# A change to a kernel

A Trainium2 kernel in raw Bass. Each change is traced through the code before it is run; then its result is given, and at the end why.

## The inputs

From the reference program:

~~~python
D_MODEL = 1024
BATCH = 1
SEQ = 256
DEPTH = 1
DEC_BATCH = 8
DEC_SEQ = 4
PAST_LEN = 2048
PAGE_SIZE = 128
A_HEADS = 8
A_HEAD_DIM = 64
A_WIDTH = A_HEADS * A_HEAD_DIM
DILATED = ((128, 1), (512, 4), (2048, 16))
WIN_MAX = max(w for w, _ in DILATED)
QB = 128
POOL_WINDOWS = (2, 4, 8, 16)
POOL_GROUPS = len(POOL_WINDOWS)
B_WIDTH = D_MODEL - A_WIDTH
POOL_GROUP_DIM = B_WIDTH // POOL_GROUPS
POOL_STATE = max(POOL_WINDOWS) - 1
MIX_IN = 3 * A_WIDTH + B_WIDTH
MIX_OUT = A_WIDTH + B_WIDTH
N_MEM = 256
X_HEADS = 4
X_HEAD_DIM = D_MODEL // X_HEADS
X_WIDTH = X_HEADS * X_HEAD_DIM
N_EXPERTS = 32
TOP_K = 4
D_FF = D_MODEL
SWIGLU_LIMIT = 7.0
SWIGLU_ALPHA = 1.702
MOE_BLOCK = 128
N_BUCKETS = 32
REL_MAX_DIST = WIN_MAX
RMS_EPS = 1e-6
NEG = -1e30
kernel_name = 'hybrid_dilated_pool_moe_decode_step'
_drawn_inputs = setup_inputs
def setup_inputs(seed: int = 0) -> dict:
    key = jax.random.key(seed)
    ks = iter(jax.random.split(key, 32))
    def nrm(shape, scale=1.0):
        return jax.random.normal(next(ks), shape, jnp.float32) * scale
    def gain(shape):
        return 1.0 + nrm(shape, 0.05)
    lb = min(WIN_MAX, PAST_LEN)
    return {
        'x_prompt': nrm((BATCH, SEQ, D_MODEL)),
        'x_sample': nrm((DEC_BATCH, DEC_SEQ, D_MODEL)),
        'cache_k_win': nrm((DEPTH, DEC_BATCH, lb, A_HEADS, A_HEAD_DIM)),
        'cache_v_win': nrm((DEPTH, DEC_BATCH, lb, A_HEADS, A_HEAD_DIM)),
        'state_pool': nrm((DEPTH, DEC_BATCH, POOL_STATE, B_WIDTH)),
        'cache_mem_k': nrm((DEPTH, DEC_BATCH, N_MEM, X_HEADS, X_HEAD_DIM)),
        'cache_mem_v': nrm((DEPTH, DEC_BATCH, N_MEM, X_HEADS, X_HEAD_DIM)),
        'mem_prompt': nrm((BATCH, N_MEM, D_MODEL)),
        'rel_bias': nrm((N_BUCKETS, A_HEADS), 0.5),
        'g_mix': gain((DEPTH, D_MODEL)),
        'w_in': nrm((DEPTH, D_MODEL, MIX_IN), D_MODEL ** -0.5),
        'w_pool': nrm((DEPTH, POOL_GROUPS, POOL_GROUP_DIM, POOL_GROUP_DIM), POOL_GROUP_DIM ** -0.5),
        'pool_scale': gain((DEPTH, B_WIDTH)),
        'w_out': nrm((DEPTH, MIX_OUT, D_MODEL), MIX_OUT ** -0.5),
        'g_mem': gain((DEPTH, D_MODEL)),
        'g_x': gain((DEPTH, D_MODEL)),
        'w_xq': nrm((DEPTH, D_MODEL, X_WIDTH), D_MODEL ** -0.5),
        'w_xk': nrm((DEPTH, D_MODEL, X_WIDTH), D_MODEL ** -0.5),
        'w_xv': nrm((DEPTH, D_MODEL, X_WIDTH), D_MODEL ** -0.5),
        'w_xo': nrm((DEPTH, X_WIDTH, D_MODEL), X_WIDTH ** -0.5),
        'g_ff': gain((DEPTH, D_MODEL)),
        'w_router': nrm((DEPTH, D_MODEL, N_EXPERTS), D_MODEL ** -0.5),
        'b_router': nrm((DEPTH, N_EXPERTS), 0.01),
        'w_gate_up': nrm((DEPTH, N_EXPERTS, D_MODEL, 2 * D_FF), D_MODEL ** -0.5),
        'b_gate_up': nrm((DEPTH, N_EXPERTS, 2 * D_FF), 0.01),
        'w_down': nrm((DEPTH, N_EXPERTS, D_FF, D_MODEL), D_FF ** -0.5),
        'b_down': nrm((DEPTH, N_EXPERTS, D_MODEL), 0.01),
        'g_final': gain((D_MODEL,)),
    }
def setup_inputs(seed=0):
    import zlib
    import numpy as np
    out = dict(_drawn_inputs(seed))
    spreads = {}
    factors = {'g_x': 3.142, 'b_gate_up': 8.0, 'b_down': 8.0}
    for name, (base, spread) in spreads.items():
        noise = np.random.default_rng([zlib.crc32(name.encode()), seed]).standard_normal(out[name].shape)
        drawn = base * np.exp(spread * noise) if base else spread * noise
        out[name] = __import__('jax').numpy.asarray(drawn.astype(out[name].dtype))
    for name, factor in factors.items():
        out[name] = (out[name] * factor).astype(out[name].dtype)
    return out
~~~

## The kernel

This version passes the check below. Parts that the changes do not touch are left out, as marked.

~~~python
import math
from contextlib import ExitStack
import concourse.bass as bass
import numpy as np
from concourse import mybir
P = 128
D = 1024
KC = D // P
SEQ, DEC_B, DEC_T = 256, 8, 4
NS = DEC_B * DEC_T
T = SEQ + NS
TOK = [(0, P), (P, P), (SEQ, NS)]
PAST = 2048
HEADS, HD = 8, 64
AW = HEADS * HD
NMEM, XH, XHD = 256, 4, 256
POOLW = (2, 4, 8, 16)
STATE = max(POOLW) - 1
# ... lines 19 to 25 left out
NEG = -1e30
EPS = 1e-6
BUCKETS = 32
TOEP = 384
# ... lines 30 to 41 left out
def constants():
# ... lines 43 to 45 left out
    toep = bias_rows(dist, np.where(ok, np.log(np.maximum(count, 1)), NEG))
# ... lines 47 to 79 left out
def build(nc, i, o):
# ... lines 81 to 84 left out
    with ctx:
        def sb(name, shape, dt=f32):
            return ctx.enter_context(nc.sbuf_tensor(name, shape, dt))
        def sem(name):
            return ctx.enter_context(nc.semaphore(name))
# ... lines 90 to 93 left out
        hn = sb("hn", [P, 3, D])
# ... lines 95 to 97 left out
        mv = sb("mv", [P, 2, D])
        att = sb("att", [P, 10112])
        scr = sb("scr", [P, 2048])
        ident = sb("ident", [P, P])
        iota = sb("iota", [P, 2 * CAP])
        ones = sb("ones", [P, P])
# ... lines 104 to 106 left out
        eps = sb("eps", [P, 1])
# ... lines 108 to 111 left out
        slimf = slim[:, :, :].rearrange("p k n -> p (k n)")
# ... lines 113 to 122 left out
        qkvn = att[:, 0:4608].rearrange("p (c t n) -> p c t n", c=3, n=AW)
        qT = att[:, 4608:5760].rearrange("p (c n) -> p c n", n=T)
        kT = att[:, 5760:6912].rearrange("p (c n) -> p c n", n=T)
        UP = STATE + SEQ
        uP = att[:, 6912:6912 + 4 * UP].rearrange("p (g n) -> p g n", n=UP)
        bias = att[:, 8000:10048].rearrange("p (h n) -> p h n", n=SEQ)
        mvf = mv[:, :, :].rearrange("p t n -> p (t n)")
        dT = mvf[:, 0:1152].rearrange("p (g n) -> p g n", n=T)
        US = STATE + DEC_T
        uS = mvf[:, 1152:1152 + 4 * DEC_B * US].rearrange("p (g b n) -> p g b n", b=DEC_B, n=US)
        unew = mvf[:, 1760:1888].rearrange("p (g n) -> p g n", n=NS)
# ... lines 134 to 139 stand in the diff
        wpool = scr[:, 1536:2048].rearrange("p (g n) -> p g n", n=P)
        sum_p = [scr[:, 0:UP], scr[:, UP:2 * UP]]
        sum_s = [scr[:, 600 + 152 * s:600 + 152 * s + 152].rearrange("p (b n) -> p b n", n=US) for s in range(2)]
        lg = [scr[:, 512 * s:512 * s + 512].rearrange("p (h n) -> p h n", n=NMEM) for s in range(2)]
        pT = [scr[:, 1024 + 512 * s:1536 + 512 * s].rearrange("p (c n) -> p c n", n=P) for s in range(2)]
        toep_sb = att[0:HEADS, 8000:8000 + TOEP]
        anti = hn[:, 2, 788:788 + P]
        S_ = [small[:, 128 * s:128 * s + 96].rearrange("p (k t h) -> p k t h", k=3, t=DEC_T) for s in range(2)]
        bs = att[:, 10048:10048 + 64]
        bsw = sb("bsw", [P, 3, DEC_T, HEADS])
        bfr = sb("bfr", [NS, DEC_B, DEC_T, HEADS])
# ... lines 151 to 159 left out
        stat = small[:, 384:440]
# ... lines 161 to 204 left out
        rest = scr[:, D:2 * D]
        MROWS = [P, P, 3 * NS]
        TURN = 7
        bank = [ctx.enter_context(nc.psum_tensor(f"bank{b}", [P, 512], f32)) for b in range(8)]
        sx_bank = bank[7]
        jobs = []
        def add(*name):
            jobs.append(name)
# ... lines 213 to 223 stand in the diff
        for c in range(3):
            add("qkv", 1, c)
        for t in range(DEC_T):
            add("qb", 0, t)
# ... lines 228 to 270 left out
        for kind, n in CROSS:
# ... lines 272 to 295 left out
        def take(pe, *name):
            b, use = place(name)
            if use:
                pe.wait_ge(bank_free[b], use)
            return bank[b], bank_full[b]
        def product(eng, *name):
            b, use = place(name)
            eng.wait_ge(bank_full[b], use + 1)
            return bank[b], bank_free[b]
# ... lines 305 to 307 left out
        loaded = {}
        def load(eng, name, out, in_):
            eng.dma_start(out, in_).then_inc(loaded[name], 16)
        for n in ("x0", "x1", "x2", "rel", "cbias", "cfresh", "cfirst", "ident", "before", "iota", "gcol", "wr",
                  "state", "wpool", "pscale", "toep", "mem", "expert", "diag", "xdiag", "braw0", "braw1", "braw2", "brow", "bdn",
                  "gfin", "anti"):
            loaded[n] = sem(f"loaded_{n}")
# ... lines 315 to 326 left out
        toep_out = sem("toep_out")
        consts = sem("consts")
        cleared = sem("cleared")
# ... lines 330 to 335 stand in the diff
        scaled = sem("scaled")
        scored = sem("scored")
        gmax = sem("gmax")
# ... lines 339 to 357 left out
        stored = {n: sem(f"stored_{n}") for n in ("copies", "kv", "pool", "mk", "mv", "y")}
        dve_done = sem("dve_done")
        act_done = sem("act_done")
# ... lines 361 to 377 left out
        for b in range(DEC_B):
            for src, dst in (("cache_k_win", "k_win_sample"), ("cache_v_win", "v_win_sample")):
                for h in range(2):
                    pieces.append(tuple(ap.rearrange("s h d -> (s h d)").rearrange("(c j a n) -> c a j n", c=2, a=16, j=8)[h]
                                        for ap in (o[dst][0, b, 0:KEEP], i[src][0, b, DEC_T:PAST])))
# ... lines 383 to 385 left out
        SLIM = ["w_xk", "w_xv", "w_out", "w_xq", "w_xo"]
        LEAVES = [0, 4, 1, 5, 2, 6, 3, 7]
        SLIM_LAST = [("mk", 1, 1), ("mv", 1, 1), ("out", 2), ("xq", 7), None]
# ... lines 389 to 403 stand in the diff
            load(sp, "wpool", wpool, i["w_pool"][0].rearrange("g c e -> c g e"))
            load(sp, "pscale", pscale[:, :], i["pool_scale_col"])
            load(sp, "iota", iota[:, :], i["c_iota"])
# ... lines 407 to 423 left out
                for r in range(3):
                    sp.dma_start(dst[r:P:4, 4:8, :], far[r]).then_inc(s, 16)
            sp.wait_ge(cleared, 1)
            window(kfirst, i["cache_k_win"], 0, k_in[0])
            b, use = place(("tr1", 2, 1))
            sp.wait_ge(bank_full[b], use + 1)
            load(sp, "mem", hn[:, 0:2, :], i["mem_prompt"][0].rearrange("(p t) d -> p t d", p=P))
            load(sp, "diag", own, i["c_diag"])
            load(sp, "anti", anti, i["c_anti"])
            copy(COPIES.pop(0))
            sp.wait_ge(toep_out, 16)
            skew = bass.AP(toep_dram.tensor, 0, [[1, P], [TOEP, HEADS], [1, SEQ]])
            load(sp, "toep", bias, skew)
# ... lines 437 to 495 left out
            sp.wait_ge(stored["mv"], 16)
# ... lines 497 to 536 left out
        def _(pool):
            step = [0]
            def link(ins):
                step[0] += 1
                ins.then_inc(pool_done, 1)
                pool.wait_ge(pool_done, step[0])
            nc.gpsimd.memset(ones[:, :], 1.0).then_inc(consts, 1)
            nc.gpsimd.memset(kfirst[:, 4:8, :], 0.0).then_inc(cleared, 1)
            pool.dma_start(o["pool_sample"][0, :, 0:STATE - DEC_T, :], i["state_pool"][0, :, DEC_T:STATE, :]).then_inc(stored["pool"], 16)
# ... lines 546 to 551 left out
            pool.dma_start(o["pool_prompt"][0, 0], pool_rows[0:STATE, 0:512]).then_inc(stored["pool"], 16)
            read_out(pool, "uts")
            pool.dma_start(o["pool_sample"][0, :, STATE - DEC_T:STATE, :], pool_rows[:, 512:1024]).then_inc(stored["pool"], 16)
            for b in range(DEC_B):
                pool.wait_ge(scored, b + 1)
                nc.gpsimd.partition_all_reduce(gm, mx, P, bass.bass_isa.ReduceOp.max).then_inc(gmax, 1)
                if b == 0:
                    for c, (kp, ks) in ((1, ("k_win_prompt", "k_win_sample")), (2, ("v_win_prompt", "v_win_sample"))):
                        read_out(pool, "qkv", 0, c), read_out(pool, "qkv", 1, c), read_out(pool, "qkv", 2)
                        pool.dma_start(o[kp][0, 0].rearrange("(t p) h d -> p t (h d)", p=P), qkvn[:, c, 0:2, :]).then_inc(stored["kv"], 16)
                        pool.dma_start(o[ks][0, :, KEEP:PAST].rearrange("b t h d -> b t (h d)"),
                                       qkvn[0:NS, c, 2, :]).then_inc(stored["kv"], 16)
                pool.wait_ge(zpart, b + 1)
                nc.gpsimd.partition_all_reduce(zz, zs, P, bass.bass_isa.ReduceOp.add).then_inc(zall, 1)
                if b in (3, 4):
                    if b == 3:
# ... lines 568 to 570 left out
                        pool.dma_start(o["mem_k_prompt"][0, 0].rearrange("(p t) h d -> p t (h d)", p=P),
                                       hn[:, 0:2, :]).then_inc(stored["mk"], 16)
# ... lines 573 to 575 left out
            pool.dma_start(o["mem_v_prompt"][0, 0].rearrange("(p t) h d -> p t (h d)", p=P), mv[:, :, :]).then_inc(stored["mv"], 16)
            for s in range(3):
                pool.wait_ge(loaded[f"braw{s}"], 16)
# ... lines 579 to 582 left out
            for s in (1, 2):
                link(nc.gpsimd.tensor_copy(parts[32 * s:32 * s + 32, :], braw[32 * s:32 * s + 32, :]))
            link(nc.gpsimd.tensor_tensor(braw[64:96, :], braw[64:96, :], parts[64:96, :], ALU.subtract))
            nc.gpsimd.tensor_copy(parts[64:96, :], braw[64:96, :]).then_inc(parts_in, 1)
# ... lines 587 to 593 stand in the diff
            link(nc.gpsimd.tensor_tensor(rest, rest, hparts[0][:, 1, :], ALU.subtract))
            link(nc.gpsimd.tensor_copy(hparts[0][:, 2, :], rest))
            pool.wait_ge(tall, 1)
            pool.wait_ge(stored["mv"], 16)
            link(nc.gpsimd.tensor_copy(hparts2, hn[0:96, 2, :]))
            for s in (1, 2):
                r = slice(NS * s, NS * s + NS)
                link(nc.gpsimd.tensor_tensor(hn[r, 2, :], hn[r, 2, :], hparts2[r, :], ALU.subtract))
                link(nc.gpsimd.tensor_copy(hparts2[r, :], hn[r, 2, :]))
# ... lines 603 to 609 stand in the diff
                c = slice(512 * h, 512 * h + 512)
                link(nc.gpsimd.tensor_copy(hparts[1][:, 0, c], hn[:, 1, c]))
                link(nc.gpsimd.tensor_tensor(rest[:, c], hn[:, 1, c], hparts[1][:, 0, c], ALU.subtract))
                link(nc.gpsimd.tensor_copy(hparts[1][:, 1, c], rest[:, c]))
# ... lines 614 to 619 left out
            pool.wait_ge(stored["mv"], 16)
        @block.scalar
        def _(act):
            A = nc.scalar.activation
            step = [0]
            def link(ins):
                step[0] += 1
                ins.then_inc(act_done, 1)
                act.wait_ge(act_done, step[0])
            def root(col, n, src, junk, wait_eps=False):
# ... lines 630 to 650 stand in the diff
                for s in range(4):
                    ins = A(win[32 * s:32 * s + 32, 8, :], win[96:128, s, :], ACT.Copy)
                ins.then_inc(done, 1)
            def late_keys(b):
# ... lines 655 to 659 left out
            def turned_in(t):
                t0, n = TOK[t]
                for name, dst in (("trq", qT), ("trk", kT)):
                    ps, s = product(act, name, t)
                    A(dst[:, :, t0:t0 + n], ps[:, :].rearrange("p (c n) -> p c n", n=P)[:, :, 0:n], ACT.Copy).then_inc(s, 1)
# ... lines 665 to 669 left out
            for c in range(3):
                ins = A(qkvn[0:NS, c, 2, :], ps[NS * c:NS * c + NS, :], ACT.Copy, scale=HD ** -0.5 if c == 0 else 1.0)
            ins.then_inc(s, 1)
            ps, s = product(act, "utp")
            A(pool_rows[0:STATE, 0:512], ps[0:STATE, :], ACT.Copy).then_inc(s, 1)
            ps, s = product(act, "uts")
            A(pool_rows[:, 512:1024], ps[0:NS, :], ACT.Copy).then_inc(s, 1)
            turned_in(2), turned_in(0)
            act.wait_ge(loaded["pscale"], 16)
# ... lines 679 to 687 stand in the diff
                nk = P * (UNITS[u][1] + 1)
                act.wait_ge(summed, 2 * u + 2)
                for h in range(2):
                    A(lg[u % 2][:, h, 0:nk], lg[u % 2][:, h, 0:nk], ACT.Exp, bias=stat[:, 8 + 4 * (u % 2) + h:9 + 4 * (u % 2) + h],
                      accum_out=stat[:, 10 + 4 * (u % 2) + h:11 + 4 * (u % 2) + h]).then_inc(expd, 1)
            def unit_pt(u):
                w = 2 * P * (UNITS[u][1] + 1)
                ps, s = product(act, "pt", u)
                A(pT[u % 2].rearrange("p c n -> p (c n)")[:, 0:w], ps[:, 0:w], ACT.Copy).then_inc(s, 1)
            def unit_out(u):
                hp, qt = UNITS[u]
                ps, s = product(act, "o", u)
                A(tb[:, hp, P * qt:P * qt + P], ps[:, 0:P], ACT.Copy).then_inc(s, 1)
            def fill(name):
                kind, t, h = name
                ps, s = product(act, *name)
                if kind == "trm":
                    for c in range(4):
                        ins = A(ta[:, 4 * h + c, P * t:P * t + P], ps[:, P * c:P * c + P], ACT.Copy,
# ... lines 707 to 717 stand in the diff
            def sample_out(b):
                ps, s = product(act, "pvt", b)
                c0 = SEQ + DEC_T * b
# ... lines 721 to 726 stand in the diff
            for b in range(1, DEC_B):
                unit_pt(b - 1)
                if b >= 2:
                    sample_out(b - 2)
# ... lines 731 to 753 left out
            def keys_in(b):
                for m in range(2):
                    ps, s = product(act, "trck", b, m, 0)
                    A(ktm[b % 2][:, 0:4, P * m:P * m + P], ps[:, :].rearrange("p (c n) -> p c n", n=P), ACT.Copy).then_inc(s, 1)
            act.wait_ge(stored["kv"], 64)
            keys_in(0), keys_in(1)
            for c in range(8):
                ps, s = product(act, "xq", c)
                A(tb[:, c, :], ps[:, 0:T], ACT.Copy, scale=XHD ** -0.5).then_inc(s, 1)
            def prompt_exp(u):
                act.wait_ge(summed, 17 + u)
                ps, _ = product(act, "xs", u)
                A(lg[u % 2][:, 0, :], ps[:, 0:256], ACT.Exp, bias=stat[:, 8 + 4 * (u % 2):9 + 4 * (u % 2)],
                  accum_out=stat[:, 10 + 4 * (u % 2):11 + 4 * (u % 2)]).then_inc(expd, 1)
                b_, _ = place(("xs", u))
                A(lg[u % 2][:, 1, :], ps[:, 256:512], ACT.Exp, bias=stat[:, 9 + 4 * (u % 2):10 + 4 * (u % 2)],
                  accum_out=stat[:, 11 + 4 * (u % 2):12 + 4 * (u % 2)]).then_inc(bank_free[b_], 1)
            def prompt_pt(u):
                ps, s = product(act, "xpt", u)
                A(pT[u % 2].rearrange("p c n -> p (c n)"), ps[:, :], ACT.Copy).then_inc(s, 1)
            def prompt_out(u):
                hp, qt = XUNITS[u]
                ps, s = product(act, "xo_", u)
                A(ta[:, 4 * hp:4 * hp + 4, P * qt:P * qt + P], ps[:, :].rearrange("p (c n) -> p c n", n=P), ACT.Copy).then_inc(s, 1)
            for kind, n in CROSS:
# ... lines 779 to 783 left out
                elif kind == "xpt":
                    if n == 2:
                        act.wait_ge(xmax_in, 1)
                        A(px, sx_bank[:, 0:NMEM], ACT.Exp, bias=stat[:, 40:41], accum_out=stat[:, 41:42]).then_inc(xexp, 1)
# ... lines 788 to 797 left out
            for g in range(2):
                ps, s = product(act, "pvxt", g)
                A(ta[:, :, SEQ + 16 * g:SEQ + 16 * g + 16], ps[:, 0:128].rearrange("p (c n) -> p c n", n=16), ACT.Copy).then_inc(s, 1)
            for t in ROUTED:
                n = TOK[t][1]
                for part in ([("xo", t, 0), ("xo", t, 1)] if t < 2 else [("xo", 2)]):
# ... lines 804 to 810 stand in the diff
            act.wait_ge(toph, 1)
            for t, (t0, n) in enumerate(TOK):
                A(gate[0:n, t, :], top[0:n, t, 0:4], ACT.Exp, bias=stat[0:n, 20 + t:21 + t], accum_out=stat[0:n, 24 + t:25 + t]).then_inc(gexp, 1)
            act.wait_ge(gt_full, 1)
            A(gT, bank_b[0:EXPERTS, 0:T], ACT.Copy).then_inc(gt_in, 1)
            act.wait_ge(most_in, 1)
            crowd = act.value_load(most[0:1, 0:1], min_val=0, max_val=T)
            act.sem_inc(y_read, 1)
            def step_(n, i, pair):
                act.wait_ge(gc_in, n + 1)
                A(sg, gc, ACT.Sigmoid, scale=1.702).then_inc(sg_in, 1)
                if i % 2:
                    act.wait_ge(back_full, pair + 1)
                    A(back[i // 2], bank_b[:, 0:T], ACT.Copy).then_inc(back_in, 1)
                act.wait_ge(at_full, n + 1)
                A(aT.rearrange("p j h n -> p (j h n)"), bank_t[:, :], ACT.Copy).then_inc(at_in, 1)
# ... lines 827 to 844 left out
        def _(dve):
            V = nc.vector
            step = [0]
            def link(ins):
                step[0] += 1
                ins.then_inc(dve_done, 1)
                dve.wait_ge(dve_done, step[0])
            def inverse_root(col, n, count):
                dve.wait_ge(squares, count)
                r, v, w = stat[0:n, col:col + 1], meansq[0:n, col:col + 1], meansq[0:n, 40:41]
                V.tensor_scalar(v, v, 1.0 / D, EPS, ALU.mult, ALU.add)
                link(V.reciprocal(r, r))
                link(V.tensor_tensor(w, r, r, ALU.mult))
                link(V.tensor_tensor(w, w, v, ALU.mult))
                link(V.tensor_scalar(w, w, -0.5, 1.5, ALU.mult, ALU.add))
                link(V.tensor_tensor(r, r, w, ALU.mult))
            def norm(col, n, src, dst, count):
                inverse_root(col, n, count)
                V.tensor_scalar(dst, src, stat[0:n, col:col + 1], None, ALU.mult).then_inc(normed, 1)
            def norm_turned(t, n, count):
                norm(16 + t, n, x[0:n, t, :].rearrange("n (p k) -> n k p", k=KC), hn[0:n, t, :].rearrange("n (k p) -> n k p", p=P), count)
            def gained(name, dst, col, tiles=(0, 1, 2)):
                for t in tiles:
                    t0, n = TOK[t]
                    for h in range(2):
                        ps, s = product(dve, name, t, h)
                        V.tensor_tensor(dst[:, 4 * h:4 * h + 4, t0:t0 + n], ps[:, :].rearrange("p (c n) -> p c n", n=P)[:, :, 0:n],
                                        col[:, 4 * h:4 * h + 4].unsqueeze(2).broadcast_to([P, 4, n]), ALU.mult).then_inc(s, 1)
            V.memset(eps[:, :], EPS).then_inc(consts, 1)
# ... lines 874 to 891 stand in the diff
            read_out(dve, "state")
            for g, w in enumerate(POOLW):
                sp_, ss_ = uP[:, g, :], uS[:, g]
                m, turn = 1, 0
                while m < w:
                    dp, dss = sum_p[turn], sum_s[turn]
                    V.tensor_tensor(dp[:, 2 * m - 1:UP], sp_[:, 2 * m - 1:UP], sp_[:, m - 1:UP - m], ALU.add)
                    link(V.tensor_tensor(dss[:, :, 2 * m - 1:US], ss_[:, :, 2 * m - 1:US], ss_[:, :, m - 1:US - m], ALU.add))
# ... lines 900 to 907 left out
                dve.sem_inc(pooled, 1)
# ... lines 909 to 918 left out
            def logits(u):
# ... lines 920 to 924 left out
                for h in range(2):
                    ps, s = product(dve, "s", u, h)
                    V.tensor_tensor(lg[u % 2][:, h, 0:nk], ps[:, 0:nk], bias[:, 2 * hp + h, SEQ - nk:SEQ], ALU.add).then_inc(s, 1)
                for h in range(2):
                    read_out(dve, "s", u, h)
                    c = 8 + 4 * (u % 2) + h
                    V.tensor_reduce(stat[:, c:c + 1], lg[u % 2][:, h, 0:nk], AX.X, ALU.max, negate=True).then_inc(summed, 1)
            def share(u, n, nk):
                c = 10 + 4 * (u % 2)
                link(V.reciprocal(stat[:, c:c + 2], stat[:, c:c + 2]))
                V.tensor_tensor(lg[u % 2][:, :, 0:nk], lg[u % 2][:, :, 0:nk],
                                stat[:, c:c + 2].unsqueeze(2).broadcast_to([P, 2, nk]), ALU.mult).then_inc(scaled, 1)
            def shift(b):
# ... lines 938 to 943 left out
                dve.sem_inc(shifted, 1)
# ... lines 945 to 947 left out
            def shares(b):
                dve.wait_ge(zall, b + 1)
                link(V.reciprocal(zz, zz))
                V.tensor_tensor(pr[:, :, :, :].rearrange("p k t h -> p k (t h)"), pr[:, :, :, :].rearrange("p k t h -> p k (t h)"),
                                zz.unsqueeze(1).broadcast_to([P, 4, 32]), ALU.mult).then_inc(prob, 1)
            def keep(b):
# ... lines 954 to 956 left out
                else:
                    dve.wait_ge(loaded["diag"], 16)
                ps, s = product(dve, "pv", b)
                V.tensor_tensor(kept, ps[:, :], own[:, 0:AW], ALU.mult).then_inc(s, 1)
            def row(b, t):
# ... lines 962 to 965 left out
                V.tensor_tensor(pd[:, 2, :], kw[:, 8, :], ps[:, :], ALU.mult).then_inc(s, 1)
                read_out(dve, "qb", b, t)
                link(V.tensor_reduce(S_[b % 2][:, :, t, :], pd.rearrange("p k (h d) -> p k h d", d=HD), AX.X, ALU.add))
            def largest_score(b):
                s = S_[b % 2]
                link(V.tensor_tensor(s, s, bsw[:, :, :, :], ALU.add))
                link(V.tensor_reduce(mx, s.rearrange("p k t h -> p (t h) k"), AX.X, ALU.max))
                V.tensor_tensor(mx[0:NS, :], mx[0:NS, :], bfr[:, b, :, :].rearrange("p t h -> p (t h)"), ALU.max).then_inc(scored, 1)
            for h in range(2):
# ... lines 975 to 980 stand in the diff
                row(0, t)
# ... lines 982 to 989 stand in the diff
                dve.wait_ge(bank_full[b_], use + 1)
            logits(0)
            for b in range(1, DEC_B):
# ... lines 993 to 996 left out
                for t in range(DEC_T):
# ... lines 998 to 1041 left out
            for c in range(8):
                read_out(dve, "xq", c)
                V.tensor_copy(qm[:, QB * c:QB * c + QB].rearrange("p (b n) -> p b n", b=DEC_B)[:, :, 0:DEC_T],
                              tb[:, c, SEQ:T].rearrange("p (b t) -> p b t", t=DEC_T)).then_inc(qm_in, 1)
            def xmax(u):
# ... lines 1047 to 1051 left out
                V.tensor_reduce(stat[:, c:c + 2], ps[:, :].rearrange("p (h n) -> p h n", n=NMEM), AX.X, ALU.max, negate=True).then_inc(summed, 1)
# ... lines 1053 to 1065 left out
            V.tensor_reduce(stat[:, 40:41], sx_bank[:, 0:NMEM], AX.X, ALU.max, negate=True).then_inc(xmax_in, 1)
# ... lines 1067 to 1069 left out
            V.tensor_scalar(px, px, stat[:, 41:42], None, ALU.mult).then_inc(xprob, 1)
            V.memset(pxT.rearrange("p m b n -> p (m b n)"), 0.0).then_inc(xprob, 1)
            xshare(3)
            dve.wait_ge(loaded["xdiag"], 16)
            for g in range(2):
                for h in range(2):
                    ps, s = product(dve, "pvx", g, h)
                    V.tensor_tensor(xkept[g][:, 512 * h:512 * h + 512], ps[:, :], xown[:, 512 * h:512 * h + 512], ALU.mult).then_inc(s, 1)
# ... lines 1078 to 1097 left out
            dve.wait_ge(loaded["iota"], 16)
# ... lines 1099 to 1123 left out
            dve.sem_inc(s, 1)
            dve.sem_inc(most_in, 1)
            def evac_xe(half, buf, bk=bank_x):
                V.tensor_tensor(xe[buf][:, 4 * half:4 * half + 4, :], bk[:, :].rearrange("p (k n) -> p k n", n=2 * CAP),
                                gff[:, 4 * half:4 * half + 4].unsqueeze(2).broadcast_to([P, 4, 2 * CAP]), ALU.mult).then_inc(xe_in, 1)
            dve.wait_ge(loaded["expert"], 16)
            V.tensor_scalar(pick, ones[0:96, 0:CAP], expert1[:, 0:1], None, ALU.mult).then_inc(pick_in, 1)
# ... lines 1131 to 1137 left out
            dve.sem_inc(toph, 1)
# ... lines 1139 to 1150 left out
            dve.sem_inc(z_read, 1)
            def add_back(pair, q, last=False):
# ... lines 1153 to 1164 left out
                if last and q in (1, 2, 4):
                    dve.wait_ge(z_read, 5 * (pair + 1) + q + 2)
                    dve.sem_inc(xsum, 1)
            def step_(n, e, i, pair):
# ... lines 1169 to 1181 left out
                V.scalar_tensor_tensor(out=gu, in0=uc, scalar=1.0, in1=gc, op0=ALU.add, op1=ALU.mult).then_inc(gu_in, 1)
                dve.wait_ge(gu_in, n + 1)
                dve.wait_ge(sg_in, n + 1)
                V.tensor_tensor(act_.rearrange("p (j i) -> p i j", j=4), gu.rearrange("p (i j) -> p i j", j=4),
                                sg.rearrange("p (i j) -> p i j", j=4), ALU.mult).then_inc(a_in, 1)
                V.tensor_scalar(pick, ones[0:96, 0:CAP], expert1[:, ds(n + 1, 1)], None, ALU.mult).then_inc(pick_in, 1)
# ... lines 1188 to 1206 left out
            dve.wait_ge(loaded["gfin"], 16)
            for c, t in enumerate(LAST):
                n = TOK[t][1]
                inverse_root(32 + t, n, 12 + c)
                V.scalar_tensor_tensor(out=xout[t][0:n, :], in0=x[0:n, t, :], scalar=stat[0:n, 32 + t:33 + t], in1=gfin[0:n, :],
                                       op0=ALU.mult, op1=ALU.mult).then_inc(fin, 1)
        @block.tensor
        def _(pe):
            M = nc.tensor.matmul
            TR = nc.tensor.transpose
            def transposes(name, count, tiles=(0, 1, 2)):
                for t in tiles:
                    t0, n = TOK[t]
                    pe.wait_ge(normed, count + t)
                    for h in range(2):
                        ps, s = take(pe, name, t, h)
                        for c in range(4):
# ... lines 1224 to 1230 stand in the diff
            tk = [take(pe, "qkv", 0, c) for c in range(3)]
            for k in range(KC):
                pe.wait_ge(wide_in[k], 16)
                for c in range(4):
                    ins = M(tu[c][0][:, 0:T], wide[:, k, 1536 + P * c:1536 + P * c + P], ta[:, k, :], start=k == 0, stop=k == KC - 1)
                    if k == KC - 1:
                        ins.then_inc(tu[c][1], 1)
                for c in range(3):
# ... lines 1239 to 1261 stand in the diff
            for c in range(4):
                ins = TR(ps[:, ns * c:ns * c + ns], state[:, P * c:P * c + P], ident[0:ns, 0:ns])
            ins.then_inc(s, 1)
            ps, s = take(pe, "qkv", 2)
            for k in range(KC):
                for c in range(3):
                    ins = M(ps[NS * c:NS * c + NS, :], ta[:, k, SEQ:T], wide[:, k, 512 * c:512 * c + 512], start=k == 0, stop=k == KC - 1)
# ... lines 1269 to 1279 left out
            def turn_rows(t):
                t0, n = TOK[t]
# ... lines 1282 to 1297 left out
            pe.wait_ge(loaded["anti"], 16)
            turn_rows(0)
            pe.wait_ge(loaded["wpool"], 16)
            for g in range(4):
                pe.wait_ge(pooled, g + 1)
                ps, s = take(pe, "pool", g)
                M(ps[:, 0:T], wpool[:, g, :], dT[:, g, :], start=True, stop=True).then_inc(s, 1)
            def row(b, t):
# ... lines 1306 to 1312 stand in the diff
                    ins = M(tk[c][0][:, :], ta[:, k, P:2 * P], wide[:, k, 512 * c:512 * c + 512], start=k == 0, stop=k == KC - 1)
                    if k == KC - 1:
                        ins.then_inc(tk[c][1], 1)
                if k < KC - 1:
                    ins.then_inc(w_read, 1)
                for t in ROWS_AT.get(k, ()):
# ... lines 1319 to 1321 left out
            def scores(u):
                hp, qt = UNITS[u]
                nk = P * (qt + 1)
                for h in range(2):
                    ps, s = take(pe, "s", u, h)
                    r = slice(64 * h, 64 * h + 64)
                    M(ps[:, 0:nk], qT[r, hp, P * qt:P * qt + P], kT[r, hp, 0:nk], start=True, stop=True).then_inc(s, 1)
# ... lines 1329 to 1349 left out
            def rows_times(name, t, left, n, t0, halves=2):
                if t == 2:
# ... lines 1352 to 1361 left out
                    if name == "out":
                        b_, use = place((name, 2))
                        pe.wait_ge(bank_full[b_], use + 1)
                        pe.sem_inc(out_used, 1)
                    return
                tk = [take(pe, name, t, h) for h in range(2)]
                for k in range(KC):
                    if t == 0:
                        pe.wait_ge(slim_in[k], 16 * round_[0])
                    for h in range(2):
                        ins = M(tk[h][0][0:n, :], left[:, k, t0:t0 + n], slim[:, k, 512 * h:512 * h + 512], start=k == 0, stop=k == KC - 1)
                        if k == KC - 1:
                            ins.then_inc(tk[h][1], 1)
            round_ = [1]
# ... lines 1376 to 1382 stand in the diff
                    ins.then_inc(s, 1)
                elif kind in ("mk", "mv"):
                    if h == 0:
                        read_out(pe, "trm", t, 0), read_out(pe, "trm", t, 1)
                    ps, s = take(pe, *name)
                    for k in range(KC):
                        if t == 0 and h == 0:
                            pe.wait_ge(slim_in[k], 16 if kind == "mk" else 32)
                        ins = M(ps[:, :], ta[:, k, P * t:P * t + P], slim[:, k, 512 * h:512 * h + 512], start=k == 0, stop=k == KC - 1)
# ... lines 1392 to 1447 left out
            rows_times("out", 2, tb, NS, SEQ)
            def turn_keys(b):
                pe.wait_ge(ck_in[b % 4], 16 * (b // 4 + 1))
                for m in range(2):
                    for h in range(2):
                        ps, s = take(pe, "trck", b, m, h)
                        for c in range(4):
# ... lines 1455 to 1461 stand in the diff
                ps, s = take(pe, "xq", c)
                for k in range(KC):
                    if c == 0:
                        pe.wait_ge(slim_in[k], 64)
                    ins = M(ps[:, 0:T], slim[:, k, P * c:P * c + P], ta[:, k, :], start=k == 0, stop=k == KC - 1)
# ... lines 1467 to 1535 left out
            pe.wait_ge(loaded["xdiag"], 16)
# ... lines 1537 to 1544 left out
            pe.sem_inc(wide_used, 8)
# ... lines 1546 to 1549 left out
            def route(t):
                t0, n = TOK[t]
# ... lines 1552 to 1555 left out
                M(ps[0:n, 0:EXPERTS], ones[0:1, 0:n], brow, start=False, stop=True).then_inc(s, 1)
# ... lines 1557 to 1564 left out
            def position(t):
                n = TOK[t][1]
                at = ROUTED.index(t)
                pe.wait_ge(hots, at + 1)
                ps, s = take(pe, "pos", t)
                for t_ in ROUTED[:at]:
                    m = TOK[t_][1]
                    M(ps[0:n, 0:EXPERTS], ones[0:m, 0:n], msk[0:m, t_, :], start=t_ == 0, stop=False)
                M(ps[0:n, 0:EXPERTS], before[0:n, 0:n], msk[0:n, t, :], start=at == 0, stop=True).then_inc(s, 1)
            rows_times("xo", 0, ta, P, 0)
# ... lines 1575 to 1587 stand in the diff
            pe.sem_inc(slim_used, 1)
# ... lines 1589 to 1595 stand in the diff
            for t, (t0, n) in enumerate(TOK):
                ins = M(ps[0:1, 0:EXPERTS], ones[0:n, 0:1], msk[0:n, t, :], start=t == 0, stop=t == 2)
            ins.then_inc(s, 1)
            def gather(n, half, bk=bank_x):
                for k in range(4 * half, 4 * half + 4):
                    c = 2 * CAP * (k % 4)
                    for t in range(2):
                        for s in range(3):
                            M(bk[:, c:c + 2 * CAP], hparts[t][:, s, P * k:P * k + P], onehot[:, t, :], start=t == 0 and s == 0, stop=False)
# ... lines 1605 to 1615 left out
            def give_back(pair, q, buf, first=False):
                t, h = BACK[q]
                t0, m = TOK[t]
                if q == 0 and first:
                    pe.wait_ge(gt_in, 1)
                    pe.wait_ge(loaded["bdn"], 16)
# ... lines 1622 to 1707 left out
def kernel(**inputs):
# ... lines 1709 to 1714 left out
    cols = [_np.asarray(inputs[n])[0].reshape(KC, P).T for n in ("g_mix", "g_mem", "g_x", "g_ff")]
# ... lines 1716 to 1719 left out
    ins = {n: nc.dram_tensor(f"in_{n}", a.shape, _mybir.dt.from_np(a.dtype), kind="ExternalInput").ap() for n, a in arrays.items()}
# ... lines 1721 to 1724 left out
~~~

## The check

Each version is built for the chip and then run in the instruction-level simulator with its race detector on. The run must end, and the outputs must be finite and agree with the reference within bounds. A version can fail by a data race, a semaphore race, a deadlock, NaN or inf, wrong values, a read of memory that it has not written, or a refusal by the build. The simulator fills memory that was never written with NaN and refuses most reads of bytes that still belong to an earlier tile.

## Change 1, to the kernel above

~~~diff
--- before.py
+++ after.py
@@ -134,6 +134,8 @@
         mkTf = mkT[:, :, :].rearrange("p k n -> p (k n)")
         cb = mkTf[0:33, 0:TOEP + 10 * P]
         rb = mkTf[0:33, 1300:1308]
+        rdiag = mkTf[:, 1312:1568].rearrange("p (t n) -> p t n", t=2)
+        rrow = mkTf[:, 1568:1824]
         wr = mkTf[:, 0:256].rearrange("p (k n) -> p k n", n=EXPERTS)
         before = mkTf[:, 256:384]
         state = scr[0:DEC_B * STATE, 1024:1536]
@@ -213,11 +215,12 @@
         for t in range(3):
             for h in range(2):
                 add("tr1", t, h)
+        add("toep")
         for c in range(4):
             add("u", c)
         for c in range(3):
             add("qkv", 0, c)
-        add("bias_w"), add("bias_f"), add("toep"), add("state"), add("qkv", 2)
+        add("state"), add("qkv", 2)
         add("utp"), add("uts"), add("trq", 2), add("trk", 2), add("fresh", 0), add("fresh", 1), add("trq", 0), add("trk", 0)
         for g in range(4):
             add("pool", g)
@@ -330,6 +333,10 @@
         squares = sem("squares")
         normed = sem("normed")
         rb_rep = sem("rb_rep")
+        rooted = sem("rooted")
+        rdiag_in = sem("rdiag_in")
+        front_full = sem("front_full")
+        rrow_in = sem("rrow_in")
         pooled = sem("pooled")
         summed = sem("summed")
         expd = sem("expd")
@@ -389,15 +396,16 @@
         block = ctx.enter_context(nc.Block())
         @block.sync
         def _(sp):
-            for t, (t0, n) in enumerate(TOK):
+            load(sp, "ident", ident[:, :], i["c_ident"])
+            for t in (0, 2, 1):
+                t0, n = TOK[t]
                 src = i["x_prompt"][0, t0:t0 + n, :] if t < 2 else i["x_sample"].rearrange("b t d -> (b t) d")
                 load(sp, f"x{t}", x[0:n, t, :], src)
-            load(sp, "ident", ident[:, :], i["c_ident"])
             load(sp, "gcol", gcol[:, :, :], i["g_all"])
             load(sp, "rel", rb[0:BUCKETS, :], i["rel_bias"])
+            load(sp, "cbias", cb[:, 0:TOEP + 6 * P + 4 * NS], i["c_bias"])
             for k in range(KC):
                 sp.dma_start(wide[:, k, :], w_in[k]).then_inc(wide_in[k], 16)
-            load(sp, "cbias", cb[:, 0:TOEP + 6 * P + 4 * NS], i["c_bias"])
             load(sp, "cfresh", fmask[:, :], i["c_fresh"])
             load(sp, "state", state, i["state_pool"][0].rearrange("b s d -> (b s) d"))
             load(sp, "cfirst", bs, i["c_first"])
@@ -587,7 +595,7 @@
             pool.wait_ge(parts_in, 1)
             b_, use = place(("pvxt", 1))
             pool.wait_ge(bank_full[b_], use + 1)
-            pool.wait_ge(normed, 9)
+            pool.wait_ge(normed, 5)
             link(nc.gpsimd.tensor_copy(hparts[0][:, 0, :], hn[:, 0, :]))
             link(nc.gpsimd.tensor_tensor(rest, hn[:, 0, :], hparts[0][:, 0, :], ALU.subtract))
             link(nc.gpsimd.tensor_copy(hparts[0][:, 1, :], rest))
@@ -603,7 +611,7 @@
             link(nc.gpsimd.tensor_tensor(hn[64:96, 2, :], hn[64:96, 2, :], hparts2[64:96, :], ALU.subtract))
             nc.gpsimd.tensor_copy(hparts2[64:96, :], hn[64:96, 2, :]).then_inc(hparts_in, 1)
             pool.wait_ge(hparts_in, 1)
-            pool.wait_ge(normed, 11)
+            pool.wait_ge(normed, 7)
             b_, use = place(("xo", 1, 1))
             pool.wait_ge(bank_full[b_], use + 1)
             for h in range(2):
@@ -630,21 +638,22 @@
                 link(A(junk, src, ACT.Square, accum_out=meansq[0:n, col:col + 1]))
                 A(stat[0:n, col:col + 1], meansq[0:n, col:col + 1], ACT.Sqrt, bias=eps[0:n, :], scale=1.0 / D).then_inc(squares, 1)
             act.wait_ge(consts, 2)
-            for t, (t0, n) in enumerate(TOK):
+            link(A(stat[:, 35:36], eps[:, :], ACT.Sqrt))
+            for t in (2, 0, 1):
+                n = TOK[t][1]
                 act.wait_ge(loaded[f"x{t}"], 16)
                 root(t, n, x[0:n, t, :], hn[0:n, t, :])
             def rows_out(t):
                 for c in range(3):
                     ps, s = product(act, "qkv", t, c)
-                    A(qkvn[:, c, t, :], ps[:, :], ACT.Copy, scale=HD ** -0.5 if c == 0 else 1.0).then_inc(s, 1)
-            for c in range(4):
-                ps, s = product(act, "u", c)
-                A(uP[:, c, STATE:UP], ps[:, 0:SEQ], ACT.Copy)
-                link(A(unew[:, c, :], ps[:, SEQ:T], ACT.Copy))
-                A(uS[:, c, :, STATE:US], ps[:, SEQ:T].rearrange("p (b t) -> p b t", t=DEC_T), ACT.Copy).then_inc(s, 1)
-            rows_out(0)
+                    A(qkvn[:, c, t, :], ps[:, :], ACT.Copy, scale=stat[:, 28 + t:29 + t] if c == 0 else stat[:, t:t + 1]).then_inc(s, 1)
             ps, s = product(act, "toep")
             A(toep_sb, ps[0:HEADS, 0:TOEP], ACT.Copy).then_inc(s, 1)
+            act.wait_ge(loaded["mem"], 16)
+            for t in range(2):
+                root(3 + t, P, hn[:, t, :], slimf[:, 512:512 + D])
+            act.wait_ge(rooted, 1)
+            rows_out(0)
             ps, s = product(act, "state")
             A(uS[:, :, :, 0:STATE], ps[:, 0:480].rearrange("p (g b n) -> p g b n", g=4, n=STATE), ACT.Copy).then_inc(s, 1)
             def late_rows(win, done):
@@ -679,9 +688,6 @@
             for g in range(4):
                 ps, s = product(act, "pool", g)
                 A(tb[:, 4 + g, :], ps[:, 0:T], ACT.Copy, scale=pscale[:, g:g + 1]).then_inc(s, 1)
-            act.wait_ge(loaded["mem"], 16)
-            for t in range(2):
-                root(3 + t, P, hn[:, t, :], mkTf[:, 0:D] if t == 0 else mkTf[:, D:2 * D])
             rows_out(1)
             turned_in(1)
             def unit_exp(u):
@@ -707,11 +713,11 @@
                                 scale=gcol[:, 1, 4 * h + c:4 * h + c + 1])
                     ins.then_inc(s, 1)
                 elif kind == "mk":
-                    A(hn[:, t, 512 * h:512 * h + 512], ps[:, :], ACT.Copy).then_inc(s, 1)
+                    A(hn[:, t, 512 * h:512 * h + 512], ps[:, :], ACT.Copy, scale=stat[:, 3 + t:4 + t]).then_inc(s, 1)
                 elif kind == "trmk":
                     A(mkT[:, 4 * h:4 * h + 4, P * t:P * t + P], ps[:, :].rearrange("p (c n) -> p c n", n=P), ACT.Copy).then_inc(s, 1)
                 else:
-                    A(mv[:, t, 512 * h:512 * h + 512], ps[:, :], ACT.Copy).then_inc(s, 1)
+                    A(mv[:, t, 512 * h:512 * h + 512], ps[:, :], ACT.Copy, scale=stat[:, 3 + t:4 + t]).then_inc(s, 1)
             def sample_exp(b):
                 act.wait_ge(shifted, b + 1)
                 A(pr[:, :, :, :], pp[:, :, :, :], ACT.Exp).then_inc(sexp, 1)
@@ -721,6 +727,7 @@
                 A(tb[:, 0:4, c0:c0 + DEC_T], ps[:, 0:16].rearrange("p (c t) -> p c t", t=DEC_T), ACT.Copy).then_inc(s, 1)
             unit_exp(0)
             late_keys(1)
+            act.wait_ge(rooted, 2)
             for lot in range(2):
                 for f in FILL[0, lot]:
                     fill(f)
@@ -804,7 +811,7 @@
                     read_out(act, *part)
                 root(16 + t, n, x[0:n, t, :], hn[0:n, t, :])
                 if t == 2:
-                    act.wait_ge(normed, 10)
+                    act.wait_ge(normed, 6)
                     for c in (1, 2):
                         ins = A(hn[NS * c:NS * c + NS, 2, :], hn[0:NS, 2, :], ACT.Copy)
                     ins.then_inc(tall, 1)
@@ -874,18 +881,31 @@
             V.memset(uP[:, :, 0:STATE], 0.0)
             V.memset(pp[:, 3, :, :], NEG)
             V.memset(rb[32:33, :], 1.0).then_inc(rb_rep, 1)
-            for t, (t0, n) in enumerate(TOK):
-                norm(t, n, x[0:n, t, :], hn[0:n, t, :], t + 1)
+            norm(2, NS, x[0:NS, 2, :], hn[0:NS, 2, :], 1)
             dve.wait_ge(loaded["gcol"], 16)
             gained("tr1", ta, gcol[:, 0, :])
-            ps, s = product(dve, "bias_w")
-            V.tensor_copy(bsw[:, :, :, :].rearrange("p k t h -> p (k t h)"), ps[:, 0:96]).then_inc(s, 1)
-            ps, s = product(dve, "bias_f")
+            for t in range(2):
+                inverse_root(t, P, 2 + t)
+                read = V.tensor_scalar(stat[:, 28 + t:29 + t], stat[:, t:t + 1], HD ** -0.5, None, ALU.mult)
+                if t == 1:
+                    read.then_inc(rooted, 1)
+                ins = V.tensor_scalar(rdiag[:, t, :], ident[:, :], stat[:, t:t + 1], None, ALU.mult)
+            ins.then_inc(rdiag_in, 1)
+            dve.wait_ge(front_full, 1)
+            V.tensor_copy(rrow, sx_bank[:, 0:SEQ]).then_inc(rrow_in, 1)
+            V.tensor_copy(bsw[:, 0:2, :, :], sx_bank[:, 256:272].rearrange("p (k h) -> p k h", h=HEADS).unsqueeze(2).broadcast_to([P, 2, DEC_T, HEADS]))
+            V.tensor_copy(bsw[:, 2, :, :], sx_bank[:, 272:304].rearrange("p (t h) -> p t h", h=HEADS))
             dve.wait_ge(loaded["cfresh"], 16)
             for b in range(DEC_B):
-                ins = V.tensor_tensor(bfr[:, b, :, :], ps[0:NS, 0:32].rearrange("p (t h) -> p t h", h=HEADS),
+                ins = V.tensor_tensor(bfr[:, b, :, :], sx_bank[0:NS, 304:336].rearrange("p (t h) -> p t h", h=HEADS),
                                       fmask[:, 4 * b:4 * b + 4].unsqueeze(2).broadcast_to([NS, DEC_T, HEADS]), ALU.add)
-            ins.then_inc(s, 1)
+            link(ins)
+            dve.wait_ge(rrow_in, 1)
+            for c in range(4):
+                ps, s = product(dve, "u", c)
+                V.tensor_tensor(uP[:, c, STATE:UP], ps[:, 0:SEQ], rrow, ALU.mult)
+                link(V.tensor_copy(unew[:, c, :], ps[:, SEQ:T]))
+                V.tensor_copy(uS[:, c, :, STATE:US], ps[:, SEQ:T].rearrange("p (b t) -> p b t", t=DEC_T)).then_inc(s, 1)
             dve.wait_ge(loaded["cfirst"], 16)
             for c in range(4):
                 read_out(dve, "u", c)
@@ -975,6 +995,9 @@
                 ps, s = product(dve, "fresh", h)
                 dst = bfr[:, :, :, :].rearrange("p b t (c h) -> p h c (b t)", h=2)[:, h]
                 V.tensor_tensor(dst, dst, ps[0:NS, 0:128].rearrange("p (c q) -> p c q", q=NS), ALU.add).then_inc(s, 1)
+            for t in range(2):
+                inverse_root(3 + t, P, 4 + t)
+            dve.sem_inc(rooted, 1)
             dve.wait_ge(k_in[0], 64)
             dve.wait_ge(late_k, 1)
             for t in range(DEC_T):
@@ -982,8 +1005,6 @@
             for h in range(2):
                 read_out(dve, "fresh", h)
             largest_score(0)
-            for t in range(2):
-                norm(3 + t, P, hn[:, t, :], hn[:, t, :], 4 + t)
             dve.wait_ge(loaded["toep"], 16)
             for g in range(4):
                 b_, use = place(("pool", g))
@@ -1224,7 +1245,28 @@
                             ins = TR(ps[:, P * c:P * c + n], hn[0:n, t, 512 * h + P * c:512 * h + P * c + P], ident[0:n, 0:n])
                         ins.then_inc(s, 1)
             pe.wait_ge(loaded["ident"], 16)
-            transposes("tr1", 1)
+            for t, (t0, n) in enumerate(TOK):
+                if t < 2:
+                    pe.wait_ge(loaded[f"x{t}"], 16)
+                else:
+                    pe.wait_ge(normed, 1)
+                for h in range(2):
+                    ps, s = take(pe, "tr1", t, h)
+                    for c in range(4):
+                        cols = slice(512 * h + P * c, 512 * h + P * c + P)
+                        ins = TR(ps[:, P * c:P * c + n], x[0:n, t, cols] if t < 2 else hn[0:n, t, cols], ident[0:n, 0:n])
+                    ins.then_inc(s, 1)
+            pe.wait_ge(loaded["cbias"], 16)
+            pe.wait_ge(loaded["rel"], 16)
+            pe.wait_ge(rb_rep, 1)
+            for kind in range(6):
+                c = TOEP + P * kind
+                M(sx_bank[:, 256 + 8 * kind:264 + 8 * kind], cb[:, c:c + P], rb, start=True, stop=True)
+            for t in range(DEC_T):
+                c = TOEP + 6 * P + NS * t
+                M(sx_bank[0:NS, 304 + 8 * t:312 + 8 * t], cb[:, c:c + NS], rb, start=True, stop=True)
+            ps, s = take(pe, "toep")
+            M(ps[0:HEADS, 0:TOEP], rb, cb[:, 0:TOEP], start=True, stop=True).then_inc(s, 1)
             for t in range(3):
                 read_out(pe, "tr1", t, 0), read_out(pe, "tr1", t, 1)
             tu = [take(pe, "u", c) for c in range(4)]
@@ -1239,23 +1281,11 @@
                     ins = M(tk[c][0][:, :], ta[:, k, 0:P], wide[:, k, 512 * c:512 * c + 512], start=k == 0, stop=k == KC - 1)
                     if k == KC - 1:
                         ins.then_inc(tk[c][1], 1)
-            pe.wait_ge(loaded["cbias"], 16)
-            pe.wait_ge(loaded["rel"], 16)
-            pe.wait_ge(rb_rep, 1)
-            cw = [cb[:, TOEP + P * s:TOEP + P * s + P] for s in range(6)]
-            ps, s = take(pe, "bias_w")
-            for kind in range(3):
-                for t in range(DEC_T):
-                    c = 32 * kind + 8 * t
-                    ins = M(ps[:, c:c + 8], cw[kind if kind < 2 else 2 + t], rb, start=True, stop=True)
-            ins.then_inc(s, 1)
-            ps, s = take(pe, "bias_f")
-            for t in range(DEC_T):
-                c = TOEP + 6 * P + NS * t
-                ins = M(ps[0:NS, 8 * t:8 * t + 8], cb[:, c:c + NS], rb, start=True, stop=True)
-            ins.then_inc(s, 1)
-            ps, s = take(pe, "toep")
-            M(ps[0:HEADS, 0:TOEP], rb, cb[:, 0:TOEP], start=True, stop=True).then_inc(s, 1)
+                if k == 0:
+                    pe.wait_ge(rdiag_in, 1)
+                    for t in range(2):
+                        ins = M(sx_bank[:, P * t:P * t + P], ones[:, :], rdiag[:, t, :], start=True, stop=True)
+                    ins.then_inc(front_full, 1)
             pe.wait_ge(loaded["state"], 16)
             ps, s = take(pe, "state")
             ns = DEC_B * STATE
@@ -1306,7 +1336,7 @@
                 ps, s = take(pe, "qb", b, t)
                 r = DEC_T * b + t
                 M(ps[:, :], rowsel[:, r:r + 1].broadcast_to([96, P]), qparts, start=True, stop=True).then_inc(s, 1)
-            ROWS_AT = {1: (0, 1), 3: (2,), 4: (3,)}
+            ROWS_AT = {0: (0, 1), 2: (2,), 3: (3,)}
             tk = [take(pe, "qkv", 1, c) for c in range(3)]
             for k in range(KC):
                 for c in range(3):
@@ -1376,7 +1406,6 @@
             def fill(name):
                 kind, t, h = name
                 if kind == "trm":
-                    pe.wait_ge(normed, 4 + t)
                     ps, s = take(pe, *name)
                     for c in range(4):
                         ins = TR(ps[:, P * c:P * c + P], hn[:, t, 512 * h + P * c:512 * h + P * c + P], ident[:, :])
@@ -1455,7 +1484,7 @@
                             ins = TR(ps[:, P * c:P * c + P], cmem[b % 4][:, m, 512 * h + P * c:512 * h + P * c + P], ident[:, :])
                         ins.then_inc(s, 1)
             turn_keys(0), turn_keys(1)
-            transposes("tr2", 6)
+            transposes("tr2", 2)
             for t in range(3):
                 read_out(pe, "tr2", t, 0), read_out(pe, "tr2", t, 1)
             for c in range(8):
@@ -1575,13 +1604,13 @@
             rows_times("xo", 2, ta, NS, SEQ)
             tile1 = [take(pe, "xo", 1, 0)]
             half_times(0, range(KC))
-            transposes("tr3", 9, (0,))
+            transposes("tr3", 5, (0,))
             tile1.append(take(pe, "xo", 1, 1))
             half_times(1, range(KC // 2))
             pe.wait_ge(loaded["wr"], 16)
             pe.wait_ge(loaded["brow"], 16)
             route(0)
-            transposes("tr3", 8, (2,))
+            transposes("tr3", 4, (2,))
             half_times(1, range(KC // 2, KC))
             b_, use = place(("xo", 1, 1))
             pe.wait_ge(bank_full[b_], use + 1)
@@ -1589,7 +1618,7 @@
             route(2)
             pe.wait_ge(loaded["before"], 16)
             position(0), position(2)
-            transposes("tr3", 10, (1,))
+            transposes("tr3", 6, (1,))
             route(1)
             position(1)
             ps, s = take(pe, "count")
~~~

### Trace

1. Hunks in order.
 - mkTf gains `rdiag` (columns 1312:1568) and `rrow` (1568:1824).
 - Jobs: `toep` moves up to follow `tr1`; `bias_w` and `bias_f` go.
 - New semaphores are `rooted`, `rdiag_in`, `front_full`, `rrow_in`.
 - SP loads ident first, then x0, x2, x1; `cbias` moves ahead of the wide loads.
 - Pool waits on `normed` become 5 and 7.
 - ACT: a warm-up Sqrt into stat column 35; roots in order 2, 0, 1; scales on `rows_out`, `mk`, `mv`; toep and the mem roots move forward, the latter with junk in `slimf[:, 512:1536]`; waits on `rooted` 1 and 2; `normed` 10 becomes 6.
 - DVE: only tile 2 is normed; inverse roots 0, 1, 3, 4; `rdiag`, `rrow`, bias evacuation from `sx_bank`; the `u` evacuation moves here.
 - PE: raw x transposes for tiles 0 and 1, bias matmuls into `sx_bank`, a front matmul after k=0, `ROWS_AT` shifted, the `trm` wait removed, transpose counts reduced.

2. Counts. `squares` goes 1 for tile 2, 2 and 3 for tiles 0 and 1, 4 and 5 for mem. DVE asks 1, `2 + t`, `4 + t`: matched. `normed` loses four of its first five increments, so every later value falls by 4: tr2 6→2, tr3 tile 0 9→5, tile 2 8+2→4+2=6, tile 1 10+1→6+1=7, Pool 9→5 and 11→7, ACT 10→6. Consistent.

3. mkTf space. cb is loaded to 384+768+128 = 1280, rb is 1300:1308, rdiag ends at 1568, rrow at 1824, and the row has 2048. The declared cb view reaches 1664, but the highest column the matmuls read is 1280. No overlap.

4. `sx_bank` columns. `256 + 8 * kind` for kinds 0 to 5 gives 256:304; the fresh terms take 304:336; the front uses 0:256. Each is `start=True, stop=True`. The Trainium skill's PSUM page says that a first matmul clears written bits, not data, so the later front matmul leaves 256:336 intact. DVE reads only after `dve.wait_ge(front_full, 1)`, on an increment at the last front matmul, and PE matmuls complete in order. Columns 256:272 broadcast over t reproduce the old kinds 0 and 1; 272:304 reproduce `cw[2 + t]`. No bank conflict there. `place` itself is left out; `TURN = 7` agrees with bank 7 being outside the early turn.

5. Does DVE read `ident` without a wait? `gained("tr1", ...)` first takes `bank_full` of a tr1 job, which PE raised after `pe.wait_ge(loaded["ident"], 16)`. Ordered by that chain. The stat operand comes from a linked `V.tensor_tensor(r, r, w, ALU.mult)`.

6. Deadlock between PE and DVE? With seven turning banks: tr1 is 0-5, toep 6, u 7-10 in banks 0-3, qkv 0 in banks 4-6. PE taking qkv 0 c=2 needs toep read by ACT, which needs only the roots and `bank_full`. After k=0 PE waits on `rdiag_in`; DVE raises it after gained and inverse roots, before asking for u. Then DVE needs `front_full`, which PE raises at k=0. ACT waits on mem, then on `rooted` 1, neither of which needs rows_out. No cycle.

7. Rows at k=0. pool is jobs 24-27 (banks 3-6), qkv 1 is 28-30 (banks 0-2), qb is 31-34 (banks 3-6). The qb takes wait for ACT's pool copies, which do not depend on qkv 1. It proceeds.

8. `trm` loses `pe.wait_ge(normed, 4 + t)`. Could PE read hn before mem is loaded? ACT does `act.wait_ge(loaded["mem"], 16)` before `rows_out(0)`, and the take for trq 2 (job 18, bank 4) needs the free from qkv 0 c=0. PE is therefore behind the load. The stat 3+t scale is covered by `rooted` 2, raised after linked operations and before `logits(0)`, so `unit_exp(0)` does not block it.

9. Values. Raw tiles are linear in rstd: q uses stat 28+t, k and v stat t, uP is multiplied by `rrow`. The sample columns come from normed hn and take no factor. `mk` and `mv` take stat 3+t on their own partitions. The algebra holds.

10. Junk of the mem roots: `slimf[:, 512:1536]`. Aliases and the first slim load are left out, so this is undecided and carries no weight.

11. Junk of the x roots: `root(t, n, x[0:n, t, :], hn[0:n, t, :])` still writes `hn[:, 0, :]` and `hn[:, 1, :]`. Who overwrites them? SP does `b, use = place(("tr1", 2, 1))`, `sp.wait_ge(bank_full[b], use + 1)`, then `load(sp, "mem", hn[:, 0:2, :], ...)`. Before the change, tr1 tiles 0 and 1 waited for `normed`, hence for the roots of these tiles, so that bank_full covered ACT's writes.

12. The same chain after the change. PE tiles 0 and 1 wait only for `loaded["ident"]`, `loaded["x0"]` and `loaded["x1"]`. Tile 2 waits for `normed` 1, which stands on `squares` 1, the root of tile 2, ACT's first. Job (tr1,2,1) is index 5, use 0, so its take waits for no bank_free. Nothing in this chain requires `squares` 2 or 3. `rdiag_in` does, but PE waits on it only after tr1 is done.

13. Another edge to SP? The printed ones are `cleared` from Pool, whose memset depends on nothing from ACT, and the queue itself. Lines 407 to 423 are partly left out; the printed tail is the window helper's far DMA starts. No printed line orders ACT's Square of tile 0 or 1 before the mem DMA. ACT's own wait on `loaded["mem"]` orders its later reads, not these writes: on a slow ACT schedule, Square on tile 1 lands over mem rows already fetched.

14. `anti` writes `hn[:, 2, 788:916]` behind the same wait. Tile 2 does pass squares → normed → tr1 2, so that one is ordered. The exposure is hn tiles 0 and 1 alone.

15. Weighing. Counts, banks, algebra and the new PSUM use close. What remains is a write-write pair, ACT's Square junk in hn 0 and 1 against the mem DMA, whose ordering went with the norms of tiles 0 and 1. In typical timing ACT may well finish first, but no printed semaphore says so, and a detector that follows ordering should report it. The forecast is a data race on `hn[:, 0:2, :]`; the hidden SP lines and the slim junk leave some doubt.

Verdict before the run: it fails with a data race (chance of passing: 27 in 100).

### Result

The version failed with a data race.

~~~text
RaceCondition: Single-core race (core 0)
WRITE(hn) without proper synchronization with prior op WRITE(hn) which is Activation instruction #4, but this WRITE is only synchronized with Activation instructions through #3. The current op is SDMA packets on HWDGE queue of SP (qSPDynamicHW) engines 0,1,2,3,4,5,6,7,8,9,10,11,12,13,14,15 (#25 on engine 0).
Prior Instruction I-584 : ACT Activation wait:S[loaded_x0]>=16 out=[dt.float32@hn_set:[[3072, 128], [1, 1024]], dt.float32@meansq_set:[[41, 128], [1, 1]]] in=[dt.float32@x_set:[[3072, 128], [1, 1024]], 0, 1, 0] func=ActivationFunctionType.Square  update:S[act_done]++1
Current Instruction I-79 :  SP DMACopy wait:S[bank_full5]>=1 out=[dt.float32@hn_set:[[3072, 128], [1, 2048]]] in=[dt.float32@in_mem_prompt_set:[[2048, 128], [1, 2048]]] queue=qSPDynamicHW mode=Copy oob_is_err=True cce_op=AluOpType.bypass single_packet=False ant_dge_precooked=True  update:S[loaded_mem]+=16
~~~

## Trying a fix

Steps 11 to 13 found it: I-584 is the tile 0 Square, Activation #4, and I-79 the mem load, whose `bank_full5` chain covers Activations only through #3. SP needs an edge from both prompt roots; `squares` at 3 supplies it without restoring PE's norm waits.

~~~diff
--- before.py
+++ after.py
@@ -436,4 +436,5 @@
             b, use = place(("tr1", 2, 1))
             sp.wait_ge(bank_full[b], use + 1)
+            sp.wait_ge(squares, 3)
             load(sp, "mem", hn[:, 0:2, :], i["mem_prompt"][0].rearrange("(p t) d -> p t d", p=P))
             load(sp, "diag", own, i["c_diag"])
~~~

ACT raises `squares` for tiles 2, 0 and 1, each after a linked Square, so 3 covers both writes to `hn`. Increment 4 follows ACT's wait on the mem load and cannot race with this wait. The roots need only `consts` and x loads, so no cycle appears. The remaining risk is a hidden second fault, chiefly the mem roots' junk in `slimf` against left-out slim loads. Chance of passing: 72 in 100.

The patched version passed the check.

The pass confirms that the missing order lay between the prompt roots and SP's mem load; nothing was run on a chip. The patch cures the fault. It orders a little more than the pair: `squares` rises at the Sqrt behind each Square, and what SP issues after the mem load waits too. The forecast's `slimf` risk guessed at left-out loads, and the run found no such fault.

## Why change 1 failed

Two writes to the same bytes, one by an engine and one by a DMA that another engine issues, need an order carried by semaphores. The rule is the checker's; that the engines run in parallel unless a semaphore stands between them is stated by the Trainium skill's architecture page. Formerly PE's wait on `normed` for each tile carried it. A chip could be harmed: a late Square would overwrite fetched memory rows, giving wrong keys and values (not run).

The trace in hindsight. The forecast was right. Step 12 decided it, with steps 11 and 13. The message names tile 0; tile 1 had the same gap, since its Square comes later on ACT and nothing on SP's chain waited for it. Step 13 calls lines 407 to 423 partly left out; all of them are, and only the lines after them are printed. The message confirms the missing edge. Step 10 stayed open because the aliases of `slimf` and the first slim load are left out; the pass of the patched version shows no fault there, nor in the `sx_bank` reuse or the shifted `normed` counts. The remark in step 15 that ACT "may well finish first" is a guess.

To carry over. When a change takes a wait out of a chain, as when a consumer switches from a normalised copy to the raw input, check every later access whose order ran through that wait, here a DMA that reuses the old buffer after scratch writes into it.
